# A change to a kernel

A Trainium2 kernel in raw Bass. Each change is traced through the code before it is run; then its result is given, and at the end why.

## The inputs

From the reference program:

~~~python
D_MODEL = 1024
BATCH = 1
SEQ = 512
DEPTH = 1
CHUNK = 64
Q_BLOCK = 128
DA_HEADS = 4
DA_HEAD_DIM = 64
DA_WIDTH = DA_HEADS * 2 * DA_HEAD_DIM
SB_HEADS = 8
SB_HEAD_DIM = 64
SB_WIDTH = SB_HEADS * SB_HEAD_DIM
MIX_WIDTH = DA_WIDTH + SB_WIDTH
IN_WIDTH = 3 * DA_WIDTH + 3 * SB_WIDTH
REL_BUCKETS = 32
REL_MAX_DIST = 128
N_GROUPS = 4
EXPERTS_PER_GROUP = 8
N_EXPERTS = N_GROUPS * EXPERTS_PER_GROUP
TOP_K = 2
EXPERT_HIDDEN = 512
MOE_BLOCK = 256
EPS = 1e-6
CTX_LEN = 256
GRID_W = 64
FOURIER_GROUPS = 4
FOURIER_GROUP_DIM = 128
FOURIER_WIDTH = FOURIER_GROUPS * FOURIER_GROUP_DIM
MLA_HEADS = 8
QK_NOPE_DIM = 64
QK_ROPE_DIM = 32
V_HEAD_DIM = 64
Q_LORA_RANK = 256
KV_LORA_RANK = 128
MIX_WIDTH_2 = FOURIER_WIDTH + MLA_HEADS * V_HEAD_DIM
KV_COL = FOURIER_WIDTH + Q_LORA_RANK
IN_WIDTH_2 = FOURIER_WIDTH + Q_LORA_RANK + KV_LORA_RANK + QK_ROPE_DIM
D_FF = -(-8 * D_MODEL // (3 * 256)) * 256
ROPE_BASE = 10000.0
NORM_EPS = 1e-6
_drawn_inputs = setup_inputs
def setup_inputs(seed=0):
    out = dict(first_inputs(seed))
    for name, value in second_inputs(seed + 1).items():
        if name != "x":
            out[name + "_2"] = value
    return out
def setup_inputs(seed=0):
    import zlib
    import numpy as np
    out = dict(_drawn_inputs(seed))
    spreads = {}
    factors = {'qn_g': 2.677,
     'kn_g': 3.153,
     'lam_q1': 62.068,
     'sb_out_g': 2.824,
     'b_router_g': 53.608,
     'b_router_e': 6.544,
     'ctx_2': 3.155,
     'g_q_a_2': 8.0,
     'g_kv_a_2': 2.978,
     'lam_k2': 2.77,
     'subln_g': 4.071,
     'g_ffn': 2.86,
     'b_ada_2': 3.83,
     'g_post_mix_2': 4.877,
     'g_pre_ffn_2': 3.261,
     'g_post_ffn_2': 4.54}
    for name, (base, spread) in spreads.items():
        noise = np.random.default_rng([zlib.crc32(name.encode()), seed]).standard_normal(out[name].shape)
        drawn = base * np.exp(spread * noise) if base else spread * noise
        out[name] = __import__('jax').numpy.asarray(drawn.astype(out[name].dtype))
    for name, factor in factors.items():
        out[name] = (out[name] * factor).astype(out[name].dtype)
    return out
~~~

## The kernel

This version passes the check below. Parts that the changes do not touch are left out, as marked.

~~~python
from contextlib import ExitStack
import numpy as np
import concourse.bass as bass
from concourse import mybir
F32 = mybir.dt.float32
F32R = mybir.dt.float32r
SBUF_BYTES = 229376
I32 = mybir.dt.int32
ALU = mybir.AluOpType
ACT = mybir.ActivationFunctionType
AX = mybir.AxisListType.X
EPS = 1e-6
NSLOT = 5
SLOT = 4096
# ... lines 15 to 26 left out
class Steps:
    def __init__(self, e, sem):
        self.e, self.sem, self.n = e, sem, 0
    def __call__(self, ins):
        self.n += 1
        ins.then_inc(self.sem, 1)
        self.e.wait_ge(self.sem, self.n)
# ... lines 34 to 39 left out
def mm(e, o, l, r, first, last):
    return e.matmul(o, l, r, start=first, stop=last, skip_group_check=True)
# ... lines 42 to 53 left out
def body(nc, ctx, I, out):
# ... lines 55 to 60 left out
    def again(name, shape, on, at=0):
        return nc.alloc_sbuf_tensor_at(name, shape, F32R, offset=base[on] + 4 * at)
    def sem(name):
        return ctx.enter_context(nc.semaphore(name))
# ... lines 65 to 67 left out
    B23 = sb("B23", [128, 12288])
    B2, B3 = B23[:, 0:4096], B23[:, 4096:12288]
# ... lines 70 to 76 left out
    MORE = sb("MORE", [128, SLOT])
    ps = ctx.enter_context(nc.psum_tensor("ps", [128, 8, 512], F32))
    psf = ps[:, :, :].rearrange("p b n -> p (b n)")
    P = [ps[:, b, :] for b in range(8)]
# ... lines 81 to 103 left out
    g_attn, g_ffn, g_pre, g_pref, g_post, g_postf = (prm(8) for _ in range(6))
    qg, kg, sbg, slg, kvg = (prm(1) for _ in range(5))
    qag = prm(2)
    bada = prm(48)
    cc = prm(16).rearrange("p (k r) -> p k r", r=2)
    lam = prm(256)
    brt = prm(36)
    WR = prm(512).rearrange("p (c n) -> p c n", c=8)
    RB = prm(4)[0:32, :]
    assert at[0] == N_PARAM
    MOD = prm(96).rearrange("p (k r) -> p k r", r=2)
    Am = prm(16).rearrange("p (k r) -> p k r", r=2)
    Af = prm(8)
    GPm, GPf = prm(8), prm(8)
    ss, rs = prm(4), prm(4)
    sso, rso = prm(16), prm(16)
    nlam = prm(1)
    lt = prm(4)
    mx, nm, zz, rz = (prm(6) for _ in range(4))
    S = prm(8).rearrange("p (j t) -> p j t", j=2)
    small = prm(64)
    epsc = prm(1)
    incl = prm(32)
    xn = B1[:, :].rearrange("p (t n) -> p t n", t=4)
    junk, JX = TMP[:, 0:1024], TMP[:, 1024:2048]
# ... lines 129 to 135 stand in the diff
    ADA_AT = {1: 0, 4: 1, 6: 2, 9: 3, 11: 4, 13: 5}
    SK_BANKS, DV_BANKS = (4, 5, 6, 3), (4, 5, 6, 3)
    UH, UL = ([again(f"{n}{k}", [128, 1024], "ring", SLOT * 3 + 2048 * k + a) for k in range(2)] for n, a in (("UH", 0), ("UL", 1024)))
    NORM = [ring[:, 0, 1280:1792], LW[:, 0:512]]
    TB = TO[:, 0:2048].rearrange("p (h n) -> p h n", h=4)
    SSQ = B2[:, 3584:4096]
    OD = TO[:, 2048:4096].rearrange("p (t n) -> p t n", t=4)
    CS = MISC[:, 0:256].rearrange("p (k r) -> p k r", r=32)
    lj, jk = MISC[:, 256:320], MISC[:, 320:448]
    ce = small[:, 0:16].rearrange("p (k r) -> p k r", r=2)
    AD = [TMP[:, 2048 + 512 * g:2560 + 512 * g] for g in range(2)] + [B2[:, 2048 + 512 * g:2560 + 512 * g] for g in range(2)]
    Z0 = small[:, 32:48]
    E = [[TMP[:, 1024 * k + 512 * j:1024 * k + 512 * j + 512] for j in range(2)] for k in range(3)]
    WT = [TMP[:, 3072 + 512 * k:3584 + 512 * k] for k in range(2)]
    DA = [(qt, h) for qt in (3, 2, 1, 0) for h in range(4)]
    oT = B3[:, 4096:6144].rearrange("p (m n) -> p m n", m=4)
    LP = [TMP[:, 1280 * k:1280 * k + 1280] for k in range(2)]
    AE = [TMP[:, 2560:3840], ring[:, 4, 2560:3840], ring[:, 0, 0:1280]]
    LH = [again(f"LH{k}", [128, 1280], "ring", SLOT * 4 + 1280 * k) for k in range(2)]
    LL = [again(f"LL{k}", [128, 1280], "TMP", 1280 * k) for k in range(2)]
    TRI = again("TRI", [128, 256], "TMP", 3840)
    ntr, nor = TRI[:, 0:128], TRI[:, 128:256]
    off = [0, 512, 896, 1152]
    grp = [(0, 512), (512, 896), (896, 1280)]
    split = [(0, 512), (512, 896), (896, 1152)]
    blocks = [[0], [1], [2, 3]]
    odv = TO[:, 2048:4096].rearrange("p (g n) -> p g n", n=128)
    OHD, OLD = again("OHD", [128, 4, 512], "B23"), again("OLD", [128, 4, 512], "B1", 2048)
    OHS, OLS = again("OHS", [128, 4, 512], "B23", 4096 + 6144), again("OLS", [128, 4, 512], "B23", 4096 + 4096)
    WO = [(0, 2), (0, 3), (0, 0), (0, 1), (1, 0), (1, 1), (1, 2), (1, 3)]
    WO_BANKS = [[0, 1, 2, 3], [6, 7, 4, 5]]
    h2T = B3[:, 0:4096].rearrange("p (c n) -> p c n", c=8)
# ... lines 168 to 174 left out
    YH, YL = again("YH", [128, 1024], "TMP", 2048), again("YL", [128, 1024], "TMP", 3072)
    XG = B2[:, 0:1024]
    OHT = [again(f"OHT{k}", [128, 512], "B23", 1024 + 2560 * k) for k in range(2)]
# ... lines 178 to 203 left out
    WX = [B3[:, 0:4096], B2, ring[:, 3, :]]
# ... lines 205 to 218 left out
    FT = B3[:, 0:1281]
    FCOS, FSIN = [FT[:, 257 * k:257 * k + 257] for k in range(2)], [FT[:, 514 + 255 * k:769 + 255 * k] for k in range(2)]
    FMID = FT[0:1, 1024:1281]
    CW, SW = B3[:, 2048:2560], B3[:, 2560:3072]
    Vv = B3[:, 4352:7424].rearrange("p (t n) -> p t n", t=6)
    KV = B3[:, 7424:7936]
    catT = B2.rearrange("p (c n) -> p c n", c=8)
    HTH, HTL = again("HTH", [128, 8, 512], "ring", SLOT * 2), again("HTL", [128, 8, 512], "B1")
    CTH, CTL = again("CTH", [128, 8, 512], "ring", SLOT * 3), again("CTL", [128, 8, 512], "B23")
    WOH = [again(f"WOH{h}", [128, 8, 512], "ring", SLOT * (1 + h)) for h in range(2)]
    WOL = [again("WOL0", [128, 8, 512], "MORE"), again("WOL1", [128, 8, 512], "ring")]
    W1H, W1L = again("W1H", [128, 8, 384], "B23", 8192), again("W1L", [128, 8, 416], "MORE")
    W0H = [again(f"W0H{g}", [128, 8, 128], "B23", 1024 + 1024 * g if g < 3 else 7168) for g in range(4)]
    W0L = again("W0L", [128, 8, 512], "ring", SLOT)
# ... lines 233 to 248 left out
    AM = [B3[0:1, 1408:1536], B3[0:1, 1536:1664]]
    PT = [B[:, 0:3072].rearrange("p (k n) -> p k n", k=6) for B in (B1, B3)]
# ... lines 251 to 253 left out
    XH, XL = (again(n, [128, 8, 512], "ring", SLOT * k) for n, k in (("XH", 3), ("XL", 4)))
    WH = [again(f"WH{k}", [128, 2048], o, 0) for k, o in enumerate(("B1", "TO"))]
    WL = [again(f"WL{k}", [128, 2048], o, 2048) for k, o in enumerate(("B1", "TO"))]
    xn3 = B3[:, 4096:8192].rearrange("p (t n) -> p t n", t=4)
    HF = [TMP[:, 2048 + 256 * k:2304 + 256 * k] for k in range(4)]
    aT = B23[:, 0:11264].rearrange("p (f n) -> p f n", f=22)
# ... lines 260 to 275 left out
    use = []
# ... lines 277 to 306 left out
    where, before, landed = [], [], []
# ... lines 308 to 327 left out
            freed[k] = order[i]
        before.append(max([j for j in range(i) if where[j] == k], default=None))
        where.append(k)
        count[k] += 16
        landed.append(count[k])
    last_in_TO = max(j for j in range(len(items)) if where[j] == NSLOT + 2)
    def slot_at(i, lo, hi):
        k = where[i]
        return ring[:, k, lo:hi] if k < NSLOT else (B3[:, 0:4096], B3[:, 4096:8192], TO, MORE)[k - NSLOT][:, lo:hi]
    def slot(i, n, cols, at=0):
        return slot_at(i, at, at + n * cols).rearrange("p (c n) -> p c n", c=n)
    ADA_DA = {i: 6 + i // 2 for i in range(0, 12, 2)}
    W1, W0 = slot(i1, 8, 416), slot(i0, 8, 512)
    WQ = slot(iw, 2, 768)
    WKV = slot_at(iw, 1536, 2560)
    WF, FC = slot_at(iw, 2560, 3072), slot_at(iw, 3072, 3328)
    wv = WKV[:, 512:1024]
    WO2 = [slot(I_OUT + h, 8, 512) for h in range(2)]
    slot_in = [sem(f"slot{k}_in") for k in range(NSLOT + 4)]
    x_in = [sem(f"x{t}_in") for t in range(4)]
    unit0_in = sem("unit0_in")
    prm_in, cst_in, ohb_in, brow_out, tbr_in, zero_out = (
        sem(n) for n in ("prm_in", "cst_in", "ohb_in", "brow_out", "tbr_in", "zero_out"))
    x_sq, xs_act = sem("x_sq"), sem("xs_act")
    eps_set, zero_set, x_rstd, xn_act, xn_dve, qg_set, brow_mm, brow_cp = (
# ... lines 353 to 360 stand in the diff
    da_s, da_max, da_exp, da_w, da_T, da_wt, da_o, od_out = (
        sem(n) for n in ("da_s", "da_max", "da_exp", "da_w", "da_T", "da_wt", "da_o", "od_out"))
    ada_mm, ada_row, ada_T, ada_mod, mod_set = (sem(n) for n in ("ada_mm", "ada_row", "ada_T", "ada_mod", "mod_set"))
    tri_set, sb_z, sb_log, sb_relu, sb_lsel, sb_split, sb_s, sb_exp, sb_asel, sb_o, sb_oT = (
        sem(n) for n in ("tri_set", "sb_z", "sb_log", "sb_relu", "sb_lsel", "sb_split", "sb_s", "sb_exp", "sb_asel", "sb_o", "sb_oT"))
    sbn_act, sbn_mm, sbn_out, od_sq, od_rs, od_nrm, od_T, od_hi, od_lo, so_hi, so_lo = (
        sem(n) for n in ("sbn_act", "sbn_mm", "sbn_out", "od_sq", "od_rs", "od_nrm", "od_T", "od_hi", "od_lo", "so_hi", "so_lo"))
    wo_hi, wo_lo, wo_mm, x1 = (sem(n) for n in ("wo_hi", "wo_lo", "wo_mm", "x1"))
    h2_sq, h2_rs, h2_T, h2c_act, h2c_dve, h2n, lg_mm, lg_cp, lg_T, rt_step, ms_set, rank_mm, s0_set = (
        sem(n) for n in ("h2_sq", "h2_rs", "h2_T", "h2c_act", "h2c_dve", "h2n", "lg_mm", "lg_cp", "lg_T", "rt_step", "ms_set", "rank_mm", "s0_set"))
    eg_sub, e2_sub, eg_exp, gate_set, si_set = (sem(n) for n in ("eg_sub", "e2_sub", "eg_exp", "gate_set", "si_set"))
    oh_set, ga_mm, ga_xt, up_mm, up_sl, up_hg, hg_T, ht_cp, dn_mm2, yh_set, yl_set = (
        sem(n) for n in ("oh_set", "ga_mm", "ga_xt", "up_mm", "up_sl", "up_hg", "hg_T", "ht_cp", "down_mm", "yh_set", "yl_set"))
    tbl_out, tbl_in, idx_set, xn_out, xg_zero, row_set, cm_mm, cm_add = (
        sem(n) for n in ("tbl_out", "tbl_in", "idx_set", "xn_out", "xg_zero", "row_set", "cm_mm", "cm_add"))
    xg_in, pair_set = sem("xg_in"), sem("pair_set")
    up_half, dn_half, tail_mm, xo_sq = (sem(n) for n in ("up_half", "dn_half", "tail_mm", "xo_sq"))
    cleared = sem("cleared")
    ctx_in, cr_act, cr_dve, cT_mm, cT_dve = (sem(n) for n in ("ctx_in", "cr_act", "cr_dve", "cT_mm", "cT_dve"))
    cx_mm, cx_act, cx_dve = (sem(n) for n in ("cx_mm", "cx_act", "cx_dve"))
# ... lines 381 to 387 stand in the diff
                    sb_o, wo_lo, wo_mm, h2_sq, h2_rs, h2_T, h2c_act, h2c_dve, lg_mm, lg_cp, lg_T]
    again_ = iter(spent)
    ft_in, rope_in, out_done = (next(again_) for n in ("ft_in", "rope_in", "out_done"))
    xo_act, xo_T, hT_dve, hT_act = (next(again_) for n in ("xo_act", "xo_T", "hT_dve", "hT_act"))
    qa_mm, qa_act, qa_dve, qn_mm, kv_mm, kr_act, kvn_act, kvn_mm, kvn_dve = (
        next(again_) for n in ("qa_mm", "qa_act", "qa_dve", "qn_mm", "kv_mm", "kr_act", "kvn_act", "kvn_mm", "kvn_dve"))
    qr_mm, q_dve, q_act, kr_mm, kr_dve, pos_mm, pos_act, pos_dve, tu_mm, tu_dve = (
        next(again_) for n in ("qr_mm", "q_dve", "q_act", "kr_mm", "kr_dve", "pos_mm", "pos_act", "pos_dve", "tu_mm", "tu_dve"))
    v_mm, v_act, k_mm, k_dve, k_act, kr_pool = (next(again_) for n in ("v_mm", "v_act", "k_mm", "k_dve", "k_act", "kr_pool"))
    gr_out, gm_in, gf_in, cw_mm, cw_cp, fi_mm, fi_cp, eo_set, fc_mm, fc_cp, ft_mm, ft_cp, fo_cp = (
        next(again_) for n in ("gr_out", "gm_in", "gf_in", "cw_mm", "cw_cp", "fi_mm", "fi_cp", "eo_set", "fc_mm", "fc_cp", "ft_mm", "ft_cp", "fo_cp"))
    ml_s, ml_max, ml_e, ml_n, ml_T, ml_pt, ml_o, ml_cat = (
        next(again_) for n in ("ml_s", "ml_max", "ml_e", "ml_n", "ml_T", "ml_pt", "ml_o", "ml_cat"))
    wout_mm, gm_act, gm_dve, x3_act, x3n = (next(again_) for n in ("wout_mm", "gm_act", "gm_dve", "x3_act", "x3n"))
    h3_T, h3_act, h3_dve, h3_hi, h3_lo = (next(again_) for n in ("h3_T", "h3_act", "h3_dve", "h3_hi", "h3_lo"))
    w1_hi, w1_lo, w0_hi, w0_lo, ht0_hi, ht_hi, ht_lo = (
        next(again_) for n in ("w1_hi", "w1_lo", "w0_hi", "w0_lo", "ht0_hi", "ht_hi", "ht_lo"))
    wo2_hi, wo2_lo, ct_hi, ct_lo = (next(again_) for n in ("wo2_hi", "wo2_lo", "ct_hi", "ct_lo"))
    gu_last, last_mm, gf_u = (sem(n) for n in ("gu_last", "last_mm", "gf_u"))
    ws_hi, ws_lo, gu_mm, sg_act, at_dve, as_hi, as_lo, down_mm, gf_act, gf_dve = (
        next(again_) for n in ("ws_hi", "ws_lo", "gu_mm", "sg_act", "at_dve", "as_hi", "as_lo", "ffn_down_mm", "gf_act", "gf_dve"))
    def consumed(j):
        if j in ada_of:
            return ada_mm, ada_of[j] + 1
        if j < I_WO:
            return proj_lo, 4 * I_PROJ.index(j) + 4
# ... lines 414 to 444 left out
    def sync(e):
        def load(i):
            n = items[i].shape[1:]
            to = slot_at(i, 0, n[0]) if len(n) == 1 else slot_at(i, 0, 4096).rearrange("p (r n) -> p r n", r=2)
            e.dma_start(to, items[i]).then_inc(slot_in[where[i]], 16)
# ... lines 450 to 457 left out
        e.dma_start(bdram, brs).then_inc(brow_out, 16)
        e.wait_ge(brow_out, 16)
# ... lines 460 to 462 left out
        e.wait_ge(proj_mm, 24)
# ... lines 464 to 466 left out
        e.wait_ge(dn_mm, 8)
# ... lines 468 to 519 left out
        for k in range(4):
            for c, n in ((slice(0, 1024), 2),) if k < 3 else ((slice(0, 512), 1), (slice(512, 1024), 2)):
# ... lines 522 to 524 left out
    def gpsimd(e):
        e.wait_ge(xT_mm, 8)
# ... lines 527 to 596 left out
    def tensor(e):
        e.wait_ge(cst_in, 16)
        for k in range(4):
# ... lines 600 to 603 left out
            for c in range(8):
                t = e.transpose(P[c][:, 128 * k:128 * k + 128], xn[:, k, 128 * c:128 * c + 128], ident)
                if k == 3:
                    t.then_inc(xT_mm, 1)
        def ada_product(b):
            w, o = slot(I_ADA[b], 8, 512), P[7 if b < 6 else 5]
            if b:
                e.wait_ge(ada_mod, 2 * b - 1)
            else:
                e.wait_ge(cs_set, 4)
                e.wait_ge(brow_cp, 2)
            e.wait_ge(slot_in[where[I_ADA[b]]], landed[I_ADA[b]])
            for c in range(8):
                m = mm(e, o[32 * (c % 4):32 * (c % 4) + 32, :], CS[:, c, :], w[:, c, :], c < 4, c >= 4)
            m.then_inc(ada_mm, 1)
        def ada_turn(b):
            e.wait_ge(ada_row, b + 1)
            o, d = P[7 if b < 6 else 5], AD[b % 2 + 2 * (b // 6)]
            for j in range(4):
                t = e.transpose(o[:, 128 * j:128 * j + 128], d[:, 128 * j:128 * j + 128], ident)
            t.then_inc(ada_T, 1)
        for n in range(16):
            kind, u = n // 4, n % 4
            hi, lo = UH[n % 2][:, :], UL[n % 2][:, :]
            if kind < 2:
                hi, lo = (w.rearrange("p (c n) -> p c n", c=8) for w in (hi, lo))
# ... lines 630 to 636 stand in the diff
                        e.wait_ge(hT_lo, c + 1)
                    if c == 5 and n - 1 in ADA_AT:
                        ada_turn(ADA_AT[n - 1])
                    m = three(e, P[SK_BANKS[u] if kind else n], hi[:, c, :], lo[:, c, :], HH[:, c, :], HL[:, c, :], c == 0, c == 7)
                m.then_inc(proj_mm, 1)
                if n == 0:
                    e.wait_ge(ohb_in, 16)
                    e.wait_ge(prm_in, 16)
                    mm(e, P[6][0:4, :], RB, OHB[:, 0:512], True, True)
# ... lines 646 to 659 stand in the diff
                        ada_turn(ADA_AT[n - 1])
                    for c in range(2):
                        q = slice(128 * k, 128 * k + 128)
                        m = three(e, P[k if kind == 2 else DV_BANKS[k]], HH[:, 2 * u + c, q], HL[:, 2 * u + c, q], hi[:, c, :], lo[:, c, :],
                                  u == 0 and c == 0, u == 3 and c == 1)
                m.then_inc(proj_mm, 1)
            if n in ADA_AT:
                ada_product(ADA_AT[n])
        def place(i, c):
            lo = 256 if c == 3 else 0
            return P[3 * (i % 2) + min(c, 2)][:, lo:lo + 512 - 128 * c]
        def below(i, o, tri, tri_r, d):
            n, k = 512 - 128 * d, i % 2
            if n >= 256:
                mm(e, o, tri_r, LH[k][:, off[d]:off[d] + n], False, True)
                return mm(e, o, tri_r, LL[k][:, off[d]:off[d] + n], False, True)
            return mm(e, o, tri, LP[k][:, off[d]:off[d] + n], False, True)
        def projection(j):
            n = 16 + j
            hi, lo = (w[n % 2][:, :].rearrange("p (c n) -> p c n", c=8) for w in (UH, UL))
            if j:
                e.wait_ge(dqk_out, j)
            e.wait_ge(proj_lo, n + 1)
            for c in range(8):
                m = three(e, P[6], hi[:, c, :], lo[:, c, :], HH[:, c, :], HL[:, c, :], c == 0, c == 7)
            m.then_inc(proj_mm, 1)
        def head_norm(j):
            if j >= 3 and j % 2:
                e.wait_ge(sb_oT, (j - 1) // 2)
            if j == 0:
                e.wait_ge(ada_mod, 11)
            e.wait_ge(dn_act, 3 * j + 1)
            mm(e, P[7], blk, NORM[0], True, True).then_inc(dn_mm, 1)
        e.wait_ge(sv_out, 4)
        for i in range(10):
            if i == 1:
                e.wait_ge(dv_out, 4)
            if i < 8:
                m, r = i // 2, slice(64 * (i % 2), 64 * (i % 2) + 64)
                for g in (2, 1, 0):
# ... lines 700 to 706 stand in the diff
                if i == 1:
                    e.wait_ge(tri_set, 1)
                for g in (2, 1, 0):
                    e.wait_ge(sb_split, 6 * (i - 1) + 2 * (3 - g))
                    for c in blocks[g]:
                        o = place(i - 1, c)
                        t = below(i - 1, o, ntri, ntr, c)
                        for d in range(c + 1, 4):
                            t = below(i - 1, o[:, 128 * (d - c):512 - 128 * c], none, nor, d)
                    t.then_inc(sb_s, 1)
            if i < 8:
                if i == 0:
                    e.wait_ge(dv_out, 4)
                projection(i)
            if i >= 3 and i % 2:
                m = (i - 3) // 2
                e.wait_ge(dn_act, 3 * min(i - 1, 7) + 2)
                if m:
                    e.wait_ge(sb_oT, m)
                e.wait_ge(sb_asel, 8 * m + 8)
                for c in range(4):
                    for j, x in enumerate((2 * m, 2 * m + 1)):
                        t = mm(e, P[7][64 * j:64 * j + 64, 128 * c:512], sv[:, c, 64 * x:64 * x + 64],
                               AE[x % 3][:, off[c]:off[c] + 512 - 128 * c], c == 0, c == 3)
                t.then_inc(sb_o, 1)
# ... lines 732 to 748 left out
        def out_part(n, k):
# ... lines 750 to 763 left out
            for c in range(2):
                q = slice(128 * k, 128 * k + 128)
# ... lines 766 to 768 left out
        e.wait_ge(dqk_out, 8)
        e.wait_ge(sb_exp, 24)
        def da_scores(i):
# ... lines 772 to 775 left out
            for j in range(2):
                m = mm(e, P[p + j][:, 0:w], dq[64 * j:64 * j + 64, h, 128 * qt:128 * qt + 128], dk[64 * j:64 * j + 64, h, 0:w], True, True)
# ... lines 778 to 1018 left out
        for c in range(8):
            e.wait_ge(ht_lo, c + 1)
            for m in range(2):
                q = slice(128 * m, 128 * m + 128)
# ... lines 1023 to 1092 left out
        def channels(g, b, mid_b):
            r = slice(128 * g, 128 * g + 128)
# ... lines 1095 to 1135 left out
        def out_rows(k, h, cs):
            q = slice(128 * k, 128 * k + 128)
# ... lines 1138 to 1215 left out
        gate_up(0, slice(0, 256), (0, 1), lambda c: e.wait_ge(h3_lo, c + 1))
# ... lines 1217 to 1219 left out
        gate_up(0, slice(256, 512), (0, 1), lambda c: e.wait_ge(h3_lo, 8 + c + 1))
        for f in range(1, 22):
# ... lines 1222 to 1229 left out
            gate_up(f, slice(0, 512), (b, b + 1), lambda c: None)
# ... lines 1231 to 1246 left out
        for k, qs in ((0, (0, 1)), (1, (0, 1)), (0, (2, 3)), (1, (2, 3)), (2, range(4))):
            if k == 0 and qs[0] == 2:
                e.wait_ge(ws_lo, 33)
            for q in qs:
# ... lines 1251 to 1258 left out
    def act_pass(e):
# ... lines 1260 to 1264 left out
        e.activation(YX, P[6], ACT.Copy).then_inc(ov_act, 1)
    def scalar(e):
# ... lines 1267 to 1269 left out
        def ln(dst, src, n):
            return e.activation(dst, src, ACT.Ln, scale=1.0 / n, bias=epsc[0:src.shape[0], :])
        def rsqrt(dst):
            return e.activation(dst, dst, ACT.Exp, scale=-0.5)
# ... lines 1274 to 1277 left out
        for t in range(4):
# ... lines 1279 to 1287 left out
            if t == 2:
                e.wait_ge(x_rstd, 6)
                e.activation(xn[:, 2, :], X[:, 2, :], ACT.Identity, scale=rs[:, 2:3]).then_inc(xn_act, 1)
        def proj_high(n):
            w, u = slot(I_PROJ[n // 4], 8, 512), n % 4
            src = w[:, 2 * u:2 * u + 2, :] if n // 4 in (2, 3) else w[:, :, 128 * u:128 * u + 128]
            if n < 4:
                src = slot(I_PROJ[0], 8, 128, 1024 * u)
            if n == 0:
                e.wait_ge(unit0_in, 16)
            elif u == 0 or n == 1:
                e.wait_ge(slot_in[where[I_PROJ[n // 4]]], landed[I_PROJ[n // 4]])
            if n >= 2:
                e.wait_ge(proj_mm, n - 1)
            e.activation(UH[n % 2][:, :].rearrange("p (c n) -> p c n", c=src.shape[1]), src, ACT.Copy).then_inc(proj_hi, 1)
        proj_high(0)
        e.wait_ge(prm_in, 16)
        for c in range(8):
            e.wait_ge(xT_mm, c + 1)
            e.activation(HH[:, c, :], P[c], ACT.Identity, scale=g_attn[:, c:c + 1]).then_inc(hT_hi, 1)
        for n in range(16):
            if n == 1:
                e.wait_ge(zero_set, 2)
                e.dma_start(tdram.rearrange("(s n) w -> s (n w)", s=CAP), B1[0:64, 0:2 * NCOL]).then_inc(zero_out, 16)
                e.wait_ge(lam_dot, 2)
                e.activation(lt[:, 2:4], lt[:, 0:2], ACT.Exp).then_inc(lam_exp, 1)
                e.activation(ce, cc, ACT.Exp, scale=-1.0).then_inc(cs_exp, 1)
# ... lines 1315 to 1321 stand in the diff
                    e.activation(sv[:, k, :], P[k], ACT.Copy).then_inc(sv_out, 1)
        def logs(i, g):
            lo, hi = grp[g]
            d, n = LP[i % 2][:, lo:hi], 9 * i + 3 * (2 - g)
            if i >= 2:
                e.wait_ge(sb_s, 3 * (i - 2) + 3)
            e.wait_ge(sb_z, 3 * i + 3 - g)
            e.activation(d, P[3 * (i % 2) + g][:, 0:hi - lo], ACT.Abs).then_inc(sb_log, 1)
            e.wait_ge(sb_log, n + 1)
            e.activation(d, d, ACT.Exp, scale=-1.0).then_inc(sb_log, 1)
            e.wait_ge(sb_log, n + 2)
            e.activation(d, d, ACT.Ln, bias=1.0).then_inc(sb_log, 1)
        def exps(y, g):
            lo, hi = grp[g]
            if y >= 3:
                e.wait_ge(sb_o, (y - 3) // 2 + 1)
            e.wait_ge(sb_s, 3 * y + 3 - g)
            e.activation(AE[y % 3][:, lo:hi], P[3 * (y % 2) + g][:, 0:hi - lo], ACT.Exp).then_inc(sb_exp, 1)
        for i in range(9):
            j = i - 1
            if j == 0:
                e.wait_ge(proj_lo, 16)
            if j >= 0:
                if j:
                    e.wait_ge(dn_mm, j)
                e.wait_ge(proj_mm, 17 + j)
                e.activation(NORM[0], P[6], ACT.Square).then_inc(dn_act, 1)
            if i < 8:
                logs(i, 2)
            if j >= 0:
                if j:
                    e.wait_ge(dqk_out, j)
                e.wait_ge(dn_mm, j + 1)
                ln(NORM[1], P[7], 64).then_inc(dn_act, 1)
                e.wait_ge(dn_act, 3 * j + 2)
                rsqrt(NORM[1]).then_inc(dn_act, 1)
# ... lines 1358 to 1365 left out
        def wo_high(n):
# ... lines 1367 to 1369 left out
            if n < 2:
                e.wait_ge(proj_mm, 24)
            else:
                e.wait_ge(wo_mm, 4 * n - 4)
            e.activation(UH[n % 2][:, :].rearrange("p (c n) -> p c n", c=2), slot(I_WO + h, 8, 512)[:, 2 * u:2 * u + 2, :],
                         ACT.Copy).then_inc(wo_hi, 1)
        def so_norm(m):
            if m:
                e.wait_ge(sbn_out, m)
            else:
                e.wait_ge(dqk_out, 8)
# ... lines 1381 to 1389 left out
        def so_high(m):
            e.wait_ge(sbn_out, m + 1)
            e.activation(OHS[:, m, :], oT[:, m, :], ACT.Copy).then_inc(so_hi, 1)
        def od_rms(n):
            r = slice(12 - 4 * n, 16 - 4 * n)
# ... lines 1395 to 1398 left out
        def od_high(n):
            qt = 3 - n
            e.wait_ge(od_T, n + 1)
            e.activation(OHD[:, :, 128 * qt:128 * qt + 128], P[5].rearrange("p (m n) -> p m n", m=4), ACT.Identity, scale=slg).then_inc(od_hi, 1)
        e.wait_ge(lam_set, 3)
        e.wait_ge(sb_o, 4)
        for i in range(18):
            y = i - 2
            if y >= 0:
# ... lines 1408 to 1412 left out
                e.activation(WT[y % 2][:, 0:w], P[4][:, 0:w], ACT.Copy).then_inc(da_wt, 1)
            if i < 16:
                w, k = 128 * DA[i][0] + 128, i % 3
                e.wait_ge(da_max, 2 * i + 2)
                for j in range(2):
                    e.activation(E[k][j][:, 0:w], E[k][j][:, 0:w], ACT.Exp, bias=mx[:, 2 * k + j:2 * k + j + 1], scale=-1.0,
                                 accum_out=zz[:, k:k + 1] if j else Z0[:, i:i + 1]).then_inc(da_exp, 1)
            if y >= 0 and h == 3:
                e.wait_ge(da_o, y + 1)
                e.wait_ge(da_r, 4 - qt)
                for g in range(4):
                    r = slice(128 * g, 128 * g + 128)
                    a = e.activation(OD[:, qt, r], P[6 + qt % 2][:, r], ACT.Copy, scale=Z0[:, y - 3 + g:y - 2 + g])
# ... lines 1426 to 1451 left out
        for c in range(1, 8, 2):
            e.wait_ge(h2_T, c + 1)
            e.activation(h2T[:, c, :], P[c], ACT.Identity, scale=g_ffn[:, c:c + 1]).then_inc(h2c_act, 1)
        e.wait_ge(h2_rs, 2)
        for k in range(4):
            e.activation(xn[:, k, :], X[:, k, :], ACT.Identity, scale=rs[:, k:k + 1]).then_inc(h2n, 1)
# ... lines 1458 to 1461 left out
        def y_high(p, h):
            e.wait_ge((dn_half, dn_mm2)[h], p + 1)
            e.activation(YH[:, 512 * h:512 * h + 512], P[6 + h], ACT.Copy, scale=PAIR[:, p, 1:2]).then_inc(yh_set, 1)
# ... lines 1465 to 1495 left out
        def turned_rows(k):
            e.wait_ge(xo_T, 2 * k + 2)
            for c in range(4, 8):
                e.activation(hT[:, c, 128 * k:128 * k + 128], P[(7, 1, 5, 7)[k]][:, 128 * c - 512:128 * c - 384], ACT.Identity,
                             scale=Am[:, c, 0:1], bias=MOD[:, c, 0:1]).then_inc(hT_act, 1)
        def row_norm(k):
# ... lines 1502 to 1513 left out
            e.activation(DR[k], ident, ACT.Identity, scale=rs[:, k:k + 1]).then_inc(xo_act, 1)
# ... lines 1515 to 1522 left out
        for h in range(2):
            e.activation(W1H[:, 4 * h:4 * h + 4, :], W1[:, 4 * h:4 * h + 4, 0:384], ACT.Copy).then_inc(w1_hi, 1)
# ... lines 1525 to 1535 left out
        for c in range(1, 8):
            e.wait_ge((hT_dve, hT_act)[c // 4], 13 + c % 4)
            e.activation(HTH[:, c, :], hT[:, c, :], ACT.Copy).then_inc(ht_hi, 1)
        for m in range(4):
            e.wait_ge(cx_mm, 6 + 2 * (m // 2))
            e.activation(KB[2 * m + 1][0:64, 0:256], P[3 - m // 2][64:128, 256 * (m % 2):256 * (m % 2) + 256], ACT.Copy).then_inc(cx_act, 1)
        e.wait_ge(kv_mm, 2)
        e.activation(kraw, P[5], ACT.Copy).then_inc(kr_act, 1)
        e.wait_ge(slot_in[where[i0]], landed[i0])
        for g in range(4):
            e.activation(W0H[g][:, :, :], W0[:, :, 128 * g:128 * g + 128], ACT.Copy).then_inc(w0_hi, 1)
# ... lines 1547 to 1559 left out
        def value_rows(k, b):
            e.wait_ge(v_mm, k + 1)
            e.activation(Vv[:, k, :], P[b], ACT.Copy).then_inc(v_act, 1)
        e.wait_ge(pos_mm, 1)
        e.wait_ge(qa_dve, 2)
        e.activation(xr, P[2], ACT.Copy).then_inc(pos_act, 1)
        e.wait_ge(qr_mm, 3)
        for j in range(2):
            e.activation(QB[4 + j][0:64, :], P[3][64 * j:64 * j + 64, :], ACT.Copy).then_inc(q_act, 1)
# ... lines 1569 to 1572 left out
        e.activation(xr, P[7], ACT.Copy).then_inc(pos_act, 1)
# ... lines 1574 to 1578 left out
        e.activation(QB[6][0:64, :], P[5][0:64, :], ACT.Copy).then_inc(q_act, 1)
        for m, b in enumerate((6, 7, 0, 1)):
            e.wait_ge(k_mm, m + 1)
            e.activation(KB[2 * m + 1][0:64, 256:768], P[b][64:128, :], ACT.Copy).then_inc(k_act, 1)
        def four_rows(g, b):
# ... lines 1584 to 1586 left out
            e.activation(UT[g % 2], P[b], ACT.Copy).then_inc(fi_cp, 1)
        def channel_rows(g, b, mid_b):
# ... lines 1589 to 1591 left out
            e.activation(AG[g % 2], P[b], ACT.Copy).then_inc(fc_cp, 1)
            e.activation(AM[g % 2], P[mid_b][0:1, 0:128], ACT.Copy).then_inc(fc_cp, 1)
        def sine_rows(g, b):
# ... lines 1595 to 1597 left out
            e.activation(FS, P[b], ACT.Copy).then_inc(ft_cp, 1)
# ... lines 1599 to 1609 left out
        def wout_high(n):
            h, c = n // 4, slice(2 * (n % 4), 2 * (n % 4) + 2)
            if n % 4 == 0:
                e.wait_ge(slot_in[where[I_OUT + h]], landed[I_OUT + h])
            e.activation(WOH[h][:, c, :], WO2[h][:, c, :], ACT.Copy).then_inc(wo2_hi, 1)
        def cat_high(c, n):
            e.activation(CTH[:, c:c + n, :], catT[:, c:c + n, :], ACT.Copy).then_inc(ct_hi, 1)
# ... lines 1617 to 1624 left out
        for i in range(34):
# ... lines 1626 to 1641 left out
            if y >= 0:
# ... lines 1643 to 1649 left out
                e.activation(PT[h % 2][:, :, 128 * qt:128 * qt + 128], psf[:, 2048:2816].rearrange("p (c n) -> p c n", c=6),
                             ACT.Copy).then_inc(ml_pt, 1)
            if i < 32:
# ... lines 1653 to 1660 left out
                e.activation(E2[k], psf[:, 512 * p:512 * p + 768], ACT.Exp, bias=nm[:, k:k + 1], scale=sc,
# ... lines 1662 to 1664 left out
        def ffn_high(n):
# ... lines 1666 to 1681 left out
            e.activation(WH[n % 2][:, :].rearrange("p (c n) -> p c n", c=src.shape[1]), src, ACT.Copy).then_inc(ws_hi, 1)
        def modulated_half(s):
            r = slice(256 * s, 256 * s + 256)
            for c in range(9):
                if c in (2, 3, 6, 7):
# ... lines 1687 to 1690 left out
                    e.activation(HF[c % 4], P[b][:, 256 * (c % 2):256 * (c % 2) + 256], ACT.Identity,
                                 scale=Af[:, c:c + 1], bias=MOD[:, 24 + c:25 + c, 0]).then_inc(h3_act, 1)
                if c:
                    d = c - 1
                    e.wait_ge((h3_dve, h3_act)[d // 2 % 2], 4 * s + 2 * (d // 4) + d % 2 + 1)
                    e.activation(XH[:, d, r], HF[d % 4], ACT.Copy).then_inc(h3_hi, 1)
# ... lines 1697 to 1728 left out
        def rows_high(f):
# ... lines 1730 to 1736 left out
            e.activation(XH[:, f % 8, :], aT[:, f, :], ACT.Copy).then_inc(as_hi, 1)
# ... lines 1738 to 1753 left out
        e.activation(rs[:, 3:4], ss_b, ACT.Ln, scale=1.0 / 1024, bias=eps_b).then_inc(gf_act, 1)
# ... lines 1755 to 1782 left out
    def vector(e):
        def minus(dst, src, high):
            return e.tensor_tensor(dst, src, high, ALU.subtract)
        def times(dst, src, s, other, op1):
            return e.scalar_tensor_tensor(out=dst, in0=src, scalar=s, in1=other, op0=ALU.mult, op1=op1)
        e.memset(epsc, EPS).then_inc(eps_set, 1)
        for t, ks in ((1, (0, 1)), (3, (3,))):
# ... lines 1790 to 1793 left out
            for k in ks:
                e.wait_ge(x_rstd, 2 * k + 2)
                e.tensor_scalar(xn[:, k, :], X[:, k, :], rs[:, k:k + 1], None, ALU.mult).then_inc(xn_dve, 1)
        def proj_low(n):
# ... lines 1798 to 1802 left out
            e.wait_ge(proj_hi, n + 1)
            minus(lo, src, hi).then_inc(proj_lo, 1)
# ... lines 1805 to 1817 left out
        e.tensor_scalar(qg, qg, -0.125, None, ALU.mult).then_inc(qg_set, 1)
        for c in range(8):
            e.wait_ge(hT_hi, c + 1)
            times(HL[:, c, :], P[c], g_attn[:, c:c + 1], HH[:, c, :], ALU.subtract).then_inc(hT_lo, 1)
        for n in range(16):
            proj_low(n + 1)
            if n - 1 in ADA_AT:
                ada_rows(ADA_AT[n - 1])
            if n == 0:
                e.wait_ge(brow_mm, 1)
                e.tensor_scalar(brs[:, 0:512], P[6][0:4, :], -1.0, None, ALU.mult).then_inc(brow_cp, 1)
                e.tensor_scalar(brs[:, 512:640], P[7][0:4, 0:128], -1.0, None, ALU.mult).then_inc(brow_cp, 1)
                for j in range(2):
                    e.tensor_tensor_reduce(lj, lam[:, 128 * j:128 * j + 64], lam[:, 128 * j + 64:128 * j + 128], 1.0, 0.0,
                                           ALU.mult, ALU.add, lt[:, j:j + 1]).then_inc(lam_dot, 1)
                    e.wait_ge(lam_dot, j + 1)
            if n == 1:
                e.wait_ge(lam_exp, 1)
                e.tensor_tensor(nlam, lt[:, 3:4], lt[:, 2:3], ALU.subtract).then_inc(lam_set, 1)
                e.wait_ge(lam_set, 1)
                e.tensor_scalar(nlam, nlam, -0.2, None, ALU.add).then_inc(lam_set, 1)
                e.tensor_scalar(slg, slg, 0.8, None, ALU.mult).then_inc(lam_set, 1)
                e.wait_ge(cs_exp, 1)
                step = Steps(e, cs_set)
                step(e.tensor_scalar(ce, ce, 1.0, None, ALU.add))
                step(e.reciprocal(ce, ce))
# ... lines 1844 to 1854 stand in the diff
        e.wait_ge(proj_mm, 16)
        for k in range(4):
            e.tensor_copy(dv[:, k, :], P[DV_BANKS[k]]).then_inc(dv_out, 1)
        e.wait_ge(qg_set, 1)
        for i in range(10):
            for g in (2, 1, 0):
                if i < 8:
                    k, (lo, hi), (a, b) = i % 2, grp[g], split[g]
                    d, n = LP[k][:, lo:hi], 3 * i + 2 - g
                    e.wait_ge(sb_log, 3 * n + 3)
                    e.scalar_tensor_tensor(out=d, in0=P[3 * k + g][:, 0:hi - lo], scalar=0.0, in1=d, op0=ALU.max,
                                           op1=ALU.add).then_inc(sb_relu, 1)
                    e.wait_ge(sb_lsel, 4 * i + 4 - g)
                    e.tensor_copy(LH[k][:, a:b], LP[k][:, a:b]).then_inc(sb_split, 1)
                    e.wait_ge(sb_split, 2 * n + 1)
                    minus(LL[k][:, a:b], LP[k][:, a:b], LH[k][:, a:b]).then_inc(sb_split, 1)
                if g == 2 and 1 <= i <= 8:
                    j = i - 1
                    e.wait_ge(dn_act, 3 * j + 3)
                    times((dq, dk)[j // 4][:, j % 4, :], P[6], (qg, kg)[j // 4], NORM[1], ALU.mult).then_inc(dqk_out, 1)
            if i < 7:
                proj_low(17 + i)
            if i >= 3 and i % 2:
                m = (i - 3) // 2
                e.wait_ge(sb_o, m + 1)
                e.tensor_copy(oT[:, m, :], P[7]).then_inc(sb_oT, 1)
        def so_gain(m):
            e.wait_ge(sbn_act, 3 * m + 3)
            times(oT[:, m, :], oT[:, m, :], sbg, LW[:, 0:512], ALU.mult).then_inc(sbn_out, 1)
        def so_low(m):
            e.wait_ge(so_hi, m + 1)
            minus(OLS[:, m, :], oT[:, m, :], OHS[:, m, :]).then_inc(so_lo, 1)
# ... lines 1887 to 1897 left out
        def od_low(n):
            q = slice(128 * (3 - n), 512 - 128 * n)
            e.wait_ge(od_hi, n + 1)
            times(OLD[:, :, q], P[5].rearrange("p (m n) -> p m n", m=4), slg, OHD[:, :, q], ALU.subtract).then_inc(od_lo, 1)
        def wo_low(n):
# ... lines 1903 to 1905 left out
            minus(lo, slot(I_WO + h, 8, 512)[:, 2 * u:2 * u + 2, :], hi).then_inc(wo_lo, 1)
# ... lines 1907 to 1909 left out
        for i in range(17):
# ... lines 1911 to 1921 left out
            if i >= 1:
# ... lines 1923 to 1928 left out
                times(r1, r1, nlam, Z0[:, y:y + 1], ALU.mult).then_inc(da_w, 1)
                e.wait_ge(da_w, 2 * y + 1)
                times(E[k][0][:, 0:w], E[k][1][:, 0:w], r1, E[k][0][:, 0:w], ALU.add).then_inc(da_w, 1)
# ... lines 1932 to 2037 left out
        tt(eg, lg, bc(gtop, 4), ALU.subtract)
        tt(e2, top2, top1, ALU.subtract)
# ... lines 2040 to 2061 left out
        tt(excl, incl, own, ALU.subtract)
# ... lines 2063 to 2068 left out
        tt(ov, ov, ej, ALU.subtract)
# ... lines 2070 to 2073 left out
        tt(ov, ov, tj, ALU.subtract)
# ... lines 2075 to 2095 left out
        def y_low(p, h):
            r = slice(512 * h, 512 * h + 512)
            e.wait_ge(yh_set, 2 * p + h + 1)
            times(YL[:, r], P[6 + h], PAIR[:, p, 1:2], YH[:, r], ALU.subtract).then_inc(yl_set, 1)
# ... lines 2100 to 2120 left out
        for x in range(NE):
# ... lines 2122 to 2139 left out
            if x == 2:
                e.wait_ge(tbl_in, 32)
                for h in range(2):
                    r = slice(64 * h, 64 * h + 64)
# ... lines 2144 to 2177 left out
        for h in range(2):
            e.wait_ge(w1_hi, h + 1)
            minus(W1L[:, 4 * h:4 * h + 4, 0:384], W1[:, 4 * h:4 * h + 4, 0:384], W1H[:, 4 * h:4 * h + 4, :]).then_inc(w1_lo, 1)
# ... lines 2181 to 2184 left out
        times(KVc, P[2][:, 0:256], kvg, LW[:, 256:512], ALU.mult).then_inc(cx_dve, 1)
# ... lines 2186 to 2199 left out
        for c in range(8):
# ... lines 2201 to 2205 left out
            minus(HTL[:, c, :], hT[:, c, :], HTH[:, c, :]).then_inc(ht_lo, 1)
# ... lines 2207 to 2209 left out
        for g in range(4):
            e.wait_ge(w0_hi, g + 1)
            q = slice(128 * g, 128 * g + 128)
            minus(W0L[:, :, q], W0[:, :, q], W0H[g][:, :, :]).then_inc(w0_lo, 1)
# ... lines 2214 to 2219 left out
        def turned(g, b):
# ... lines 2221 to 2223 left out
            for h in range(4):
                r = slice(32 * h, 32 * h + 32)
                e.tensor_tensor(QB[4 * g + h][64:96, :], ur[r], RT[r], ALU.add).then_inc(tu_dve, 1)
        e.wait_ge(qa_act, 4)
        for m in range(2):
            times(qa[:, m, :], P[m], qag[:, m:m + 1], qden, ALU.mult).then_inc(qa_dve, 1)
# ... lines 2230 to 2233 left out
        times(KV, P[3], kvg, KDEN, ALU.mult).then_inc(kvn_dve, 1)
# ... lines 2235 to 2256 left out
        def folded(g, b):
# ... lines 2258 to 2261 left out
            e.tensor_tensor(UO[g % 2][:, 1:256], u[:, 1:256], P[b][:, 511:256:-1], ALU.subtract).then_inc(eo_set, 1)
            e.wait_ge(eo_set, 2 * g + 1)
            e.tensor_tensor(u[:, 1:256], u[:, 1:256], P[b][:, 511:256:-1], ALU.add).then_inc(eo_set, 1)
        def unfolded(g, b):
            e.wait_ge(ft_cp, g + 1)
            e.tensor_tensor(catT[:, g, 1:256], P[b][:, 1:256], FS[:, 257:512], ALU.subtract).then_inc(fo_cp, 1)
# ... lines 2268 to 2275 left out
        def wout_low(n):
            h, c = n // 4, slice(2 * (n % 4), 2 * (n % 4) + 2)
            e.wait_ge(wo2_hi, n + 1)
            minus(WOL[h][:, c, :], WO2[h][:, c, :], WOH[h][:, c, :]).then_inc(wo2_lo, 1)
        def cat_low(c, n, done):
            e.wait_ge(ct_hi, done)
            minus(CTL[:, c:c + n, :], catT[:, c:c + n, :], CTH[:, c:c + n, :]).then_inc(ct_lo, 1)
# ... lines 2283 to 2321 left out
        def ffn_low(n):
# ... lines 2323 to 2328 left out
            minus(lo, src, hi).then_inc(ws_lo, 1)
        def modulated_half(s):
            r = slice(256 * s, 256 * s + 256)
            for c in range(9):
# ... lines 2333 to 2339 left out
                if c:
                    d = c - 1
                    e.wait_ge(h3_hi, 8 * s + c)
                    minus(XL[:, d, r], HF[d % 4], XH[:, d, r]).then_inc(h3_lo, 1)
        def gained(k, gp, c, done, n):
            times(yt[:, c], psf[:, 1024 * k:1024 * k + 1024][:, c], rs[:, k:k + 1], gp[:, c], ALU.mult).then_inc(done, 1)
# ... lines 2346 to 2348 left out
        def product_gained(k):
# ... lines 2350 to 2352 left out
            gained(k, gpm, slice(0, 1024), gm_dve, 2 * k)
# ... lines 2354 to 2367 left out
        def rows_low(f):
            e.wait_ge(as_hi, f + 1)
            minus(XL[:, f % 8, :], aT[:, f, :], XH[:, f % 8, :]).then_inc(as_lo, 1)
# ... lines 2371 to 2385 left out
        for k in range(3):
# ... lines 2387 to 2389 left out
            gained(k, gpf, slice(0, 1024), gf_dve, 2 * k)
        halves = [slice(0, 512), slice(512, 1024)]
# ... lines 2392 to 2398 left out
        for h, c in enumerate(halves):
            e.wait_ge(gf_u, 1 + 2 * h)
            times(X[:, 3, c], yt[:, c], rs[:, 3:4], X[:, 3, c], ALU.add).then_inc(gf_dve, 1)
# ... lines 2402 to 2502 left out
    arrays, I = {}, {}
# ... lines 2504 to 2510 left out
        I[n] = nc.dram_tensor(f"in_{n}", a.shape, mybir.dt.from_np(a.dtype), kind="ExternalInput").ap()
# ... lines 2512 to 2515 left out
~~~

## The check

Each version is built for the chip and then run in the instruction-level simulator with its race detector on. The run must end, and the outputs must be finite and agree with the reference within bounds. A version can fail by a data race, a semaphore race, a deadlock, NaN or inf, wrong values, a read of memory that it has not written, or a refusal by the build. The simulator fills memory that was never written with NaN and refuses most reads of bytes that still belong to an earlier tile. The race detector takes semaphore waits and drains, with what follows from them, as order. Queue order serves between TensorE's matmuls and transposes, except in the row-tile case below; on another engine it does not order a compute instruction's write after an earlier compute instruction's read, whatever the distance. It also counts as data races, when nothing orders them, two engines on one PSUM bank and 32-partition quadrant, reads included; two matmuls from different row tiles of one tiling mode into one bank and quadrant; and two Pool instructions in which different Q7 cores both read or both write the same 16 partitions, the cores being counted from each operand's start partition. A wait on an engine's compute instruction covers its earlier compute instructions. Most reads of SBUF or PSUM bytes last written under another tensor's name are refused, padding included.

## Change 1, to the kernel above

~~~diff
--- before.py
+++ after.py
@@ -129,7 +129,10 @@
     OHB = TMP[0:32, 3072:3712]
     brs = B3[0:4, 6144:6784]
     HH, HL = (again(n, [128, 8, 512], o) for n, o in (("HH", "B23"), ("HL", "TO")))
-    dq, dk, sq, sk = (B3[:, 2048 * m:2048 * m + 2048].rearrange("p (m n) -> p m n", m=4) for m in range(4))
+    dq, dk = (B3[:, 2048 * m:2048 * m + 2048].rearrange("p (m n) -> p m n", m=4) for m in range(2))
+    KS = [again(f"KS{m}", [128, 2, 512], "B23", 8192 + 1024 * m) for m in range(4)]
+    QS = [again(f"QS{m}", [128, 2, 512], "B23" if m < 2 else "MORE", 6144 + 1024 * m if m < 2 else 1024 * m - 2048) for m in range(4)]
+    QL = again("QL", [128, 4, 512], "MORE", 2048)
     dv = B1[:, 0:2048].rearrange("p (t n) -> p t n", t=4)
     sv = B1[:, 2048:4096].rearrange("p (t n) -> p t n", t=4)
     INIT = B1[0:64, 0:2 * NCOL].rearrange("p (n w) -> p n w", w=2)
@@ -353,8 +356,8 @@
         sem(n) for n in ("eps_set", "zero_set", "x_rstd", "xn_act", "xn_dve", "qg_set", "brow_mm", "brow_cp"))
     xT_mm, hT_hi, hT_lo, proj_hi, proj_lo, proj_mm = (
         sem(n) for n in ("xT_mm", "hT_hi", "hT_lo", "proj_hi", "proj_lo", "proj_mm"))
-    dn_act, dn_mm, dqk_out, dv_out, sq_out, sk_out, sv_out = (
-        sem(n) for n in ("dn_act", "dn_mm", "dqk_out", "dv_out", "sq_out", "sk_out", "sv_out"))
+    dn_act, dn_mm, dqk_out, dv_out, s_high, s_low, sv_out = (
+        sem(n) for n in ("dn_act", "dn_mm", "dqk_out", "dv_out", "s_high", "s_low", "sv_out"))
     tb_set, lam_dot, lam_exp, lam_set, cs_exp, cs_set = (
         sem(n) for n in ("tb_set", "lam_dot", "lam_exp", "lam_set", "cs_exp", "cs_set"))
     da_r, da_q = sem("da_r"), sem("da_q")
@@ -381,7 +384,7 @@
     go_dve, go_pe, go_act, ov_dve, ov_pe, ov_act, ov_wa, ov_wb, ov_w2, ov_step, ov_done = (
         sem(n) for n in ("go_dve", "go_pe", "go_act", "ov_dve", "ov_pe", "ov_act", "ov_wa", "ov_wb", "ov_w2", "ov_step", "ov_done"))
     spent = x_in + [prm_in, cst_in, ohb_in, brow_out, tbr_in, zero_out, eps_set, x_rstd, x_sq, xs_act, xn_act, xn_dve, qg_set, brow_mm, brow_cp,
-                    xT_mm, hT_hi, hT_lo, proj_hi, proj_lo, proj_mm, dn_act, dn_mm, dqk_out, dv_out, sq_out, sk_out, sv_out,
+                    xT_mm, hT_hi, hT_lo, proj_hi, proj_lo, proj_mm, dn_act, dn_mm, dqk_out, dv_out, s_high, s_low, sv_out,
                     tb_set, lam_dot, lam_exp, lam_set, cs_exp, cs_set, da_s, da_max, da_exp, da_w, da_q, da_r, da_T, da_wt, da_o, od_out,
                     ada_mm, ada_row, ada_T, ada_mod, tri_set, sb_z, sb_log, sb_relu, sb_lsel, sb_split, sb_s, sb_exp,
                     sb_asel, sb_oT, sbn_act, sbn_mm, sbn_out, od_sq, od_rs, od_nrm, od_T, od_hi, od_lo, so_hi, so_lo, wo_hi, x1,
@@ -630,7 +633,8 @@
                 if n == 6:
                     e.wait_ge(brow_cp, 2)
                 if n == 7:
-                    e.wait_ge(sq_out, 4)
+                    e.wait_ge(s_high, 16)
+                    e.wait_ge(s_low, 8)
                 e.wait_ge(proj_lo, n + 1)
                 for c in range(8):
                     if n == 0:
@@ -646,14 +650,11 @@
                     mm(e, P[7][0:4, 0:128], RB, OHB[:, 512:640], True, True).then_inc(brow_mm, 1)
             else:
                 hi, lo = (w.rearrange("p (c n) -> p c n", c=2) for w in (hi, lo))
-                if n == 8:
-                    e.wait_ge(sq_out, 4)
-                if n == 12:
-                    e.wait_ge(sk_out, 4)
                 e.wait_ge(proj_lo, n + 1)
                 for k in range(4):
                     if k == 3 and n == 8:
-                        e.wait_ge(sk_out, 4)
+                        e.wait_ge(s_high, 24)
+                        e.wait_ge(s_low, 16)
                     if k == 3 and n == 12:
                         e.wait_ge(sv_out, 4)
                     if k == 3 and n - 1 in ADA_AT:
@@ -700,7 +701,14 @@
                     if i >= 2:
                         e.wait_ge(sb_exp, 3 * (i - 2) + 3 - g)
                     for c in blocks[g]:
-                        t = mm(e, place(i, c), sk[r, m, 128 * c:128 * c + 128], sq[r, m, 128 * c:512], c < 3, True)
+                        ks, o = KS[m][:, i % 2, 128 * c:128 * c + 128], place(i, c)
+                        qs, ql = QS[m][:, i % 2, 128 * c:512], QL[:, m, 128 * c:512]
+                        if c == 3:
+                            o = P[3 * (i % 2) + 2][:, 256:512].rearrange("p (a n) -> p a n", a=2)
+                            qs = QS[m][:, i % 2, 256:512].rearrange("p (a n) -> p a n", a=2)[:, ::-1, :]
+                            ql = QL[:, m, 256:512].rearrange("p (a n) -> p a n", a=2)[:, ::-1, :]
+                        mm(e, o, ks, qs, c < 3, False)
+                        t = mm(e, o, ks[r], ql[r], False, True)
                     t.then_inc(sb_z, 1)
             if 1 <= i < 9:
                 head_norm(i - 1)
@@ -1315,7 +1323,15 @@
             proj_high(n + 1)
             if 1 <= n <= 4:
                 e.wait_ge(proj_mm, n)
-                e.activation(sq[:, n - 1, :], P[n - 1], ACT.Copy, scale=0.125).then_inc(sq_out, 1)
+                for to in (0, 1):
+                    for j in range(2):
+                        r, d = slice(64 * j, 64 * j + 64), slice(64 * (j ^ to), 64 * (j ^ to) + 64)
+                        e.activation(QS[n - 1][d, j, :], P[n - 1][r, :], ACT.Copy, scale=0.125).then_inc(s_high, 1)
+            if 5 <= n <= 8:
+                e.wait_ge(proj_mm, n)
+                for j in range(2):
+                    r = slice(64 * j, 64 * j + 64)
+                    e.activation(KS[n - 5][r, j, :], P[SK_BANKS[n - 5]][r, :], ACT.Copy).then_inc(s_high, 1)
             if n == 12:
                 e.wait_ge(proj_mm, 12)
                 for k in range(4):
@@ -1844,11 +1860,16 @@
                 step(e.memset(CS, 0.0))
                 e.tensor_tensor(CS[:, :, 0:2], cc, ce, ALU.mult).then_inc(cs_set, 1)
                 e.tensor_copy(TRI[:, :], CST[:, C_NTRI:C_NTRI + 256]).then_inc(tri_set, 1)
+            if 1 <= n <= 4:
+                e.wait_ge(s_high, 4 * n - 2)
+                for j in range(2):
+                    r = slice(64 * j, 64 * j + 64)
+                    times(QL[r, n - 1, :], P[n - 1][r, :], 0.125, QS[n - 1][r, j, :], ALU.subtract).then_inc(s_low, 1)
             if 5 <= n <= 8:
-                if n == 5:
-                    e.wait_ge(brow_out, 16)
-                e.wait_ge(proj_mm, n)
-                e.tensor_copy(sk[:, n - 5, :], P[SK_BANKS[n - 5]]).then_inc(sk_out, 1)
+                e.wait_ge(s_high, 2 * n + 8)
+                for j in range(2):
+                    r, d = slice(64 * j, 64 * j + 64), slice(64 - 64 * j, 128 - 64 * j)
+                    minus(KS[n - 5][d, j, :], P[SK_BANKS[n - 5]][r, :], KS[n - 5][r, j, :]).then_inc(s_low, 1)
             if n - 1 in ADA_AT:
                 ada_cols(ADA_AT[n - 1])
         e.wait_ge(zero_out, 16)
~~~

### Trace

1. The hunks in order.
- Hunk 1: `sq`, `sk` go. New float32r names: `KS[m]` at B23 8192+1024m, `QS[0..1]` at B23 6144 and 7168, `QS[2..3]` at MORE 0 and 1024, `QL` at MORE 2048..4096.
- Hunks 2 and 3: `sq_out`, `sk_out` become `s_high`, `s_low`, also in `spent`.
- Hunk 4: TensorE at n == 7 needs `s_high` 16 and `s_low` 8.
- Hunk 5: the `sq_out` wait at n == 8 and the `sk_out` wait at n == 12 go; at k == 3, n == 8 it needs `s_high` 24, `s_low` 16.
- Hunk 6: each score block becomes two matmuls, K=128 then K=64 on rows `r`; block c == 3 widens to columns 256:512 with reversed halves.
- Hunk 7: ScalarE copies P[n-1] into `QS` four times (two straight, two crossed) and P[SK_BANKS] into `KS` twice.
- Hunk 8: VectorE writes `QL` and the low halves of `KS`; `brow_out` 16 and `proj_mm` waits go.

2. Counts. `s_high` gains 4 per n for n = 1..4 (16), then 2 per n for n = 5..8 (24). `s_low` gains 2 per n, 8 after n = 4, 16 after n = 8. Each has one incrementing engine. The TensorE thresholds 16/8 and 24/16 are reachable and agree.

3. ScalarE increments at n = 1: to=0, j=0 writes `QS[0][0:64,0]` from P[0][0:64], `s_high` 1; to=0, j=1 writes `QS[0][64:128,1]` from P[0][64:128], 2; to=1, j=0 writes `QS[0][64:128,0]` from P[0][0:64], 3; to=1, j=1 writes `QS[0][0:64,1]` from P[0][64:128], 4.

4. VectorE at n = 1: `e.wait_ge(s_high, 4 * n - 2)` is 2. It then reads `P[0][0:64]` and `P[0][64:128]` in `times(QL[r, n - 1, :], P[n - 1][r, :], ...)`. The SBUF input `QS[0][r, j]` is the to=0 pair, covered by value 2. Question: are VectorE's two PSUM reads ordered against ScalarE's third and fourth reads of bank 0? The wait at 2 puts only the first two copies before VectorE.

5. Other orders from ScalarE to VectorE before those reads. In the same trip VectorE passed `proj_low(2)`, needing `proj_hi` 3, which is ScalarE's `proj_high(2)`; that stands before the four copies in trip n = 1. `lam_exp` 1 and `cs_exp` 1 come earlier still. At n = 2, `ada_rows(0)` is not printed; `ada_product(0)` at TensorE n = 1 follows `proj_lo` 2, not the copies of ScalarE trip 2. No printed wait reaches increments 3 and 4.

6. The reverse order: ScalarE's to=1 copies follow the to=0 copies directly with no wait on `s_low`. So the third copy (bank 0, quadrants 0 and 1) and VectorE's j=0 instruction (bank 0, quadrants 0 and 1) are both released by the completion of the second copy at most, and nothing orders them. The same holds for the fourth copy and j=1 in quadrants 2 and 3. The Trainium skill, PSUM — Partial Sum Buffer, states that two different engines on one bank and quadrant collide, a ScalarE read with a VectorE read included. The check counts this as a data race.

7. Remaining trips: n = 2 waits 6 of 8 on bank 1, n = 3 waits 10 of 12 on bank 2, n = 4 waits 14 of 16 on bank 3. Every trip leaves two ScalarE reads outside the wait, so the conflict repeats four times.

8. The key side. n = 5: `2 * n + 8` = 18, both copies of bank 4 done; n = 6: 20, bank 5; n = 8: 24, bank 3. Here the wait covers both ScalarE reads, and through them `proj_mm` n. The PSUM reads are ordered. One input is PSUM and one SBUF, so two SBUF inputs in different quadrants do not arise; the output lands on the other 64 partitions, a shift ScalarE already makes in `KB[2 * m + 1][0:64, ...]` from `[64:128]`. Whether the build takes it for this VectorE form is not shown.

9. Removed `brow_out` wait. `brs` is B3 6144:6784, B23 10240..10880, which is `KS[2]` (8192+2048). Old `sk` started there, hence the old wait at n = 5. Now ScalarE writes `KS[2][0:64,0]` at n = 7, over partitions 0:4, columns 10240..10752, which the DMA `e.dma_start(bdram, brs)` reads. Question: is that write behind `brow_out` 16? Sync itself waits `brow_out` 16 and then may issue loads; ScalarE waits `slot_in` for `I_PROJ[1]` at proj_high(4) and `I_PROJ[2]` at proj_high(8), the latter in trip n = 7 before the write. The sync order of those loads is left out, so this stays open; it would be the same class and later than step 6.

10. Removed TensorE waits. n = 8, k = 0..2 writes banks 0..2; the n = 7 wait (`s_high` 16, `s_low` 8) precedes it on the same queue and covers all reads. k = 3 writes bank 3 after 24/16. At n = 12, banks 4, 5, 6 follow the same 24/16 wait from n = 8. Closed. n = 6 writes bank 6 after `brow_cp` 2, unchanged.

11. Space. HH takes B23 0..4096, dq 4096..6144, dk 6144..8192, overlapping `QS[0..1]`. dk is written for j = 4..7 at VectorE trips i = 5..8: `dk[:, 0]` at 6144..6656 is `QS[0][:,0]`, read by scores at i = 0; `dk[:, 3]` at 7680..8192 is `QS[1][:,1]`, read at i = 3. The writes wait `dn_act` 3j+3, behind `proj_mm` 17+j from projection(j), issued after the scores of i = j ≥ 4. Closed. `oT` at B23 8192+512m overlays `KS[0..1]` and follows `sb_o`, after scores up to i = 2m+3. MORE is also a load slot (k = NSLOT+3); the lines that time its first load are left out.

12. Arithmetic. `KS[m][:, j]` holds high on rows r and low on the others; `QS[m][:, j]` holds q-high on both halves. The K=128 product gives (k_hi + k_lo)·q_hi, the K=64 product k_hi·q_lo. For c == 3, start is false; c == 2 cleared the bank's bits and wrote 0:256, so columns 256:512 are overwritten first and accumulated second. The reversed view puts queries 384:512 at columns 256:384, as `place` expects; columns 384:512 are outside `grp[2]` (384 wide). Second matmuls of even and odd i use different row tiles but banks 0..2 against 3..5.

13. Weighing. The arithmetic and the key-side waits hold. Build refusal over float32r operands or the reversed view is possible but not shown by any printed rule. The `brs` overlap is open and later. The ScalarE and VectorE reads of bank 0 at n = 1 are unordered on every schedule and come first. The run is expected to stop on a PSUM bank conflict there.

Verdict before the run: it fails with a data race (chance of passing: 5 in 100).

### Result

The version failed with a data race.

~~~text
PsumBankConflict: PSUM bank conflict (core 0): DVE READ(ps) and the earlier Activation READ(ps) both use PSUM bank 0, partitions 0-31, and nothing orders them: the earlier instruction is Activation instruction #30 and engine DVE is only synchronized with Activation instructions through #29.
Prior Instruction I-861 : ACT Activation out=[dt.float32r@QS0_67_set+65536:[[1024, 64], [1, 512]]] in=[dt.float32@ps_set:[[4096, 64], [1, 512]], 0, 0.125, 0] func=ActivationFunctionType.Copy  update:S[s_high]++1
Current Instruction I-2434 : DVE TensorScalarPtr wait:S[s_high]>=2 out=[dt.float32r@QL_71_set:[[2048, 64], [1, 512]]] in=[dt.float32@ps_set:[[4096, 64], [1, 512]], 0.125, dt.float32r@QS0_67_set:[[1024, 64], [1, 512]]] op0=AluOpType.mult reverse0=False op1=AluOpType.subtract reverse1=False apply_transpose=False is_tensor_scalar_addr=False is_scalar_tensor_tensor=True is_tensor_tensor_scan=False negate_second_output=False  update:S[s_low]++1
~~~

## Trying a fix

Steps 4 to 6 found it: Activation #30 is `QS0`'s third copy, while `s_high` 2 reaches only #29, so bank 0's reads are unordered. VectorE needs `4 * n` in each trip. Step 9's removed `brow_out` wait may need replacing before ScalarE overwrites `brs`.

~~~diff
--- before.py
+++ after.py
@@ -1329,4 +1329,6 @@
                         e.activation(QS[n - 1][d, j, :], P[n - 1][r, :], ACT.Copy, scale=0.125).then_inc(s_high, 1)
             if 5 <= n <= 8:
+                if n == 7:
+                    e.wait_ge(brow_out, 16)
                 e.wait_ge(proj_mm, n)
                 for j in range(2):
@@ -1862,5 +1864,5 @@
                 e.tensor_copy(TRI[:, :], CST[:, C_NTRI:C_NTRI + 256]).then_inc(tri_set, 1)
             if 1 <= n <= 4:
-                e.wait_ge(s_high, 4 * n - 2)
+                e.wait_ge(s_high, 4 * n)
                 for j in range(2):
                     r = slice(64 * j, 64 * j + 64)
~~~

The counts 4, 8, 12 and 16 put all four ScalarE reads of each bank before both VectorE reads, and ScalarE waits for none of those VectorE results. Waiting for `brow_out` before `KS[2]` protects `brs`; `s_high` carries that order to VectorE. Remaining risks are the left-out load timing in MORE and the lower half of B3, and the build's view of the reversed float32r operands. A pass is more likely than not. Chance of passing: 72 in 100.

The patched version passed the check.

The run confirms that the patched version passes the check; it was not run on a chip. `e.wait_ge(s_high, 4 * n)` cures the fault and gives up VectorE's overlap with the crossed copies. The ScalarE wait on `brow_out` is not proven. The cause says it "may need replacing", a guess at left-out sync lines that step 9 leaves open, so it may be more order than needed.

## Why change 1 failed

The rule: two engines on one PSUM bank and quadrant need an order, reads included. The check and the Trainium skill, PSUM — Partial Sum Buffer, state it. In the earlier kernel ScalarE alone copied these query banks. A run on the chip is exposed to the same fault: by that page, overlapping ScalarE and VectorE reads raise `PSUM_COLLISION` and mostly return wrong data.

The trace in hindsight. The forecast was right, for the real cause. Steps 4 and 6 decided it, and they hold. Step 5 rested partly on the unprinted `ada_rows`; steps 9 and 11 on left-out sync lines and load timing. The patched version keeps the MORE placement, the cross-partition VectorE output, the float32r operands and the reversed view. The check accepts all of these, which settles the doubts of steps 8, 11 and 13 for the check. Step 9's question stays open, since the patched version waits for `brow_out` on ScalarE.

To carry over. When two engines access one PSUM bank and quadrant, as ScalarE and VectorE do in this high/low split, check that every access by one, reads included, is ordered before or after every access by the other. A wait value that counts only the copies whose SBUF output the second engine consumes does not order the first engine's later reads; they need an order too, such as a larger value, or a wait of their own behind the second engine.
